# A change to a kernel

A Trainium2 kernel in Tile. Each change is traced through the code before it is run; then its result is given, and at the end why.

## The inputs

From the reference program:

~~~python
D_MODEL = 1024
BATCH = 1
SEQ = 1024
DEPTH = 1
CHUNK = 64
P_DIM = 256
SB_HEAD_DIM = 64
SB_WIDTH = 3 * D_MODEL // 8
SB_HEADS = SB_WIDTH // SB_HEAD_DIM
SB_QBLOCK = 128
ML_HEADS = 4
ML_WIDTH = 3 * D_MODEL // 8
ML_HEAD_DIM = ML_WIDTH // ML_HEADS
CONV_K = 4
SGU_WIDTH = D_MODEL - SB_WIDTH - ML_WIDTH
SGU_GROUPS = 4
SGU_GROUP_DIM = SGU_WIDTH // SGU_GROUPS
SGU_BLOCK = 128
IN_SPLITS = (SB_WIDTH, SB_WIDTH, SB_WIDTH, ML_WIDTH, ML_WIDTH, ML_WIDTH, ML_WIDTH, ML_HEADS, ML_HEADS, SGU_WIDTH, SGU_WIDTH)
N_IN = 3 * SB_WIDTH + 4 * ML_WIDTH + 2 * ML_HEADS + 2 * SGU_WIDTH
N_GROUPS = 4
EXPERTS_PER_GROUP = 8
N_EXPERTS = N_GROUPS * EXPERTS_PER_GROUP
TOP_K = 2
D_EXPERT = D_MODEL // 4
MOE_BLOCK = 512
EPS = 1e-6
kernel_name = "hymba_style_sb_mlstm_gmlp_hmoe_ple"
F32 = jnp.float32
~~~

The reference program's inputs, by name, type and shape:

~~~text
x: float32 [1, 1024, 1024]
p: float32 [1, 1, 1024, 256]
norm1_g: float32 [1, 1024]
w_in: float32 [1, 1024, 3208]
conv_w: float32 [1, 4, 768]
conv_b: float32 [1, 768]
igate_b: float32 [1, 4]
fgate_b: float32 [1, 4]
mnorm_g: float32 [1, 384]
sb_out_g: float32 [1, 384]
sgu_ln_g: float32 [1, 256]
sgu_ln_b: float32 [1, 256]
sgu_w: float32 [1, 4, 128, 128]
sgu_b: float32 [1, 4, 128]
sgu_out_g: float32 [1, 256]
w_out: float32 [1, 1024, 1024]
norm2_g: float32 [1, 1024]
router_gw: float32 [1, 1024, 4]
router_gb: float32 [1, 4]
router_ew: float32 [1, 1024, 32]
router_eb: float32 [1, 32]
w_gate: float32 [1, 32, 1024, 256]
w_up: float32 [1, 32, 1024, 256]
w_down: float32 [1, 32, 256, 1024]
ple_norm_g: float32 [1, 1024]
ple_gate_w: float32 [1, 1024, 1024]
ple_proj_w: float32 [1, 256, 1024]
final_g: float32 [1024]
~~~

## The kernel

This version passes the check below. Parts that the changes do not touch are left out, as marked.

~~~python
import math
from contextlib import ExitStack
import concourse.bass as bass
import concourse.tile as tile
from concourse import mybir
from concourse.bass import ds
from concourse.masks import make_identity
from concourse._compat import with_exitstack
F32 = mybir.dt.float32
F16 = mybir.dt.float16
I32 = mybir.dt.int32
AF = mybir.ActivationFunctionType
OP = mybir.AluOpType
AX = mybir.AxisListType
PSUM = bass.MemoryType.PSUM
DRAM = bass.MemoryType.DRAM
P = 128
S = 1024
D = 1024
NT = S // P
KT = D // P
EPS = 1e-6
SW = 64.0
ISW = 1.0 / SW
# ... lines 25 to 27 left out
HM = 4
DM = 96
WM = HM * DM
WU = 256
NG = 4
CQA, CKA, CVA = 0, 384, 768
CQB, CKB, CVB, COB = 1152, 1536, 1920, 2304
CUC = 2696
NE = 32
EPG = 8
DE = 256
CAP = 128
# ... lines 40 to 46 stand in the diff
                  sgu_ln_g, sgu_ln_b, sgu_w, sgu_b, sgu_out_g, w_out, norm2_g,
                  router_gw, router_gb, router_ew, router_eb, w_gate, w_up, w_down,
                  ple_norm_g, ple_gate_w, ple_proj_w, final_g, out, dbg=None, stop=99):
    nc = tc.nc
    dbg = dbg or {}
    def pool(c, name, bufs=1, side="left", space=None):
        kw = {"space": space} if space is not None else {"side": side, "reuse_waits": "tile"}
        return c.enter_context(tc.tile_pool(name=name, bufs=bufs, **kw))
    const = pool(ctx, "const")
    dram = pool(ctx, "dram", space=DRAM)
    ps = pool(ctx, "ps", 1, space=PSUM)
    small = pool(ctx, "small", 4)
    jk = const.tile([P, D], F16, name="jk")
    turn = {}
    def bank(which, name, dt=F32, n=512):
        i = turn.get(which, 0)
        turn[which] = i + 1
        b = which[i % len(which)]
        return ps.tile([P, n], dt, tag="b" + b, name=name)
# ... lines 66 to 70 left out
    def rsq(ms, n, cnt, name, tag):
        a = small.tile([P, n], F32, name=name + "a", tag=tag + "a")
        nc.vector.tensor_scalar(a, ms, 1.0 / cnt, EPS, op0=OP.mult, op1=OP.add)
        r = small.tile([P, n], F32, name=name + "r", tag=tag + "r")
        nc.gpsimd.tensor_tensor(r, a, nhalf[:, :n], op=OP.pow)
        return r
    def rnorm(src, n, name, tag):
        ms = small.tile([P, 1], F32, name=name, tag=tag + "m")
        nc.scalar.activation(jk[:, :n], src, AF.Square, accum_out=ms)
        return rsq(ms, 1, n, name, tag)
    def split(hi, lo, src, scale):
        nc.scalar.activation(hi, src, AF.Copy, scale=scale)
        nc.vector.scalar_tensor_tensor(lo, src, scale, hi, op0=OP.mult, op1=OP.subtract)
    def mm3(o, a, w, first, last):
        nc.tensor.matmul(o, a[0], w[0], start=first, stop=False)
        nc.tensor.matmul(o, a[0], w[1], start=False, stop=False)
        nc.tensor.matmul(o, a[1], w[0], start=False, stop=last)
# ... lines 88 to 90 left out
    ident = const.tile([P, P], F32, name="ident")
# ... lines 92 to 102 left out
    tri = const.tile([P, P], F16, name="tri")
# ... lines 104 to 106 left out
    ones = const.tile([P, P], F16, name="ones")
    nc.vector.memset(ones, 1.0)
    one1 = const.tile([P, 1], F32, name="one1")
    nc.vector.memset(one1, 1.0)
    gy = const.tile([P, D], F32, name="gy")
    COLS = const.tile([P, 4, NT, HM], F32, name="COLS")
    gates = const.tile([P, 2, NT, HM], F32, name="gates")
    vec = const.tile([P, 64], F32, name="vec")
    zqk = dram.tile([2 * WM, S], F32, name="zqk")
    zvb = dram.tile([S, HM * (DM + 1)], F32, name="zvb")
    zob = dram.tile([S, WM], F32, name="zob")
    zyc = dram.tile([S, WU], F32, name="zyc")
    mxd = dram.tile([NT * HM, P], F32, name="mxd")
# ... lines 120 to 125 stand in the diff
    hp = pool(cL, "hT")
# ... lines 127 to 133 stand in the diff
        wl = wp.tile([P, KT, NB], F16, name=name + "l", tag="wl")
        parts = []
        for k0 in range(0, KT, 2):
            st = wp.tile([P, 2, NB], F32, name=f"{name}s{k0}", tag="wst", bufs=3)
            o = 0
            for c0, cn in cols:
                nc.sync.dma_start(st[:, :, o:o + cn],
                                  w_in[0, k0 * P:(k0 + 2) * P, c0:c0 + cn].rearrange("(k q) n -> q k n", q=P))
                o += cn
            parts.append((wh[:, k0:k0 + 2, :n], wl[:, k0:k0 + 2, :n], st[:, :, :n]))
        return wh, wl, parts
    def split_w(W):
        lo = lambda h, l, st: nc.vector.scalar_tensor_tensor(l, st, SW, h, op0=OP.mult, op1=OP.subtract)
        for n, (h, l, st) in enumerate(W[2]):
            if n:
                lo(*W[2][n - 1])
            nc.scalar.activation(h, st, AF.Copy, scale=SW)
            yield
        lo(*W[2][-1])
    def proj(name, m, n, ops, halves=True):
        pz = bank("012", name)
        for k in range(KT):
            a, w = ops(k)
            mm3(pz[:m, :n], a, w, k == 0, k == KT - 1)
            if halves and k == KT // 2 - 1:
                yield None
        yield pz
    def projT(name, W, c0, m, half):
        sl = slice(half * 512, half * 512 + 512)
        return proj(name, m, 512, lambda k: ([w[:, k, c0:c0 + m] for w in W[:2]], (hTh[:, k, sl], hTl[:, k, sl])))
    def projN(name, W, n, t, halves=True):
        sl = slice(t * P, t * P + P)
        return proj(name, P, n, lambda k: ((hTh[:, k, sl], hTl[:, k, sl]), [w[:, k, :n] for w in W[:2]]), halves)
    cR = ExitStack()
# ... lines 168 to 179 stand in the diff
        sl = slice(half * 512, half * 512 + 512)
        if qp is not None:
            for q, R in ((0, A), (1, B)):
                nc.scalar.activation(QH[R, q, sl], qp[R], AF.Copy, scale=ISW)
            for q, R in ((0, A), (1, B)):
                nc.vector.scalar_tensor_tensor(QL[R, q, sl], qp[R], ISW, QH[R, q, sl], op0=OP.mult, op1=OP.subtract)
            yield
            for T in (QH, QL):
                nc.sync.dma_start(T[B, 0, sl], T[A, 0, sl])
                nc.sync.dma_start(T[A, 1, sl], T[B, 1, sl])
        else:
            for q, R in ((0, A), (1, B)):
                nc.scalar.activation(KS[R, q, sl], kp[R], AF.Copy, scale=ISW)
            for q, R, O in ((0, A, B), (1, B, A)):
                nc.vector.scalar_tensor_tensor(KS[O, q, sl], kp[R], ISW, KS[R, q, sl],
                                               op0=OP.mult, op1=OP.subtract)
    def proj_qk(j, W, QK, *halves):
        for half in halves:
# ... lines 198 to 204 stand in the diff
        g1 = xp.tile([P, D], F32, name="g1", bufs=1)
        vrow = xp.tile([64, P], F32, name="vrow", bufs=1)
        nc.vector.memset(vrow, 0.0)
        for t in range(NT):
            sl = slice(t * P, t * P + P)
            xt = xp.tile([P, D], F32, name=f"x{t}", tag="x")
            nc.sync.dma_start(xt, x[0, sl, :])
            if t == 0:
                nc.scalar.dma_start(g1, rows(norm1_g, D))
                WV = load_w("wv", [(CVA, WA)])
                for _ in split_w(WV):
                    pass
            if t == 1:
                W0 = load_w("w0", [(CQA, P), (CKA, P)])
                for _ in split_w(W0):
                    pass
            r = rnorm(xt, D, f"r1_{t}", "n1")
# ... lines 222 to 230 left out
            if t % 4 == 3:
                for mms, then in proj_qk(0, W0, QKS[0], t // 4):
                    *_, pz = mms
                    for _ in then(pz):
                        pass
# ... lines 236 to 239 left out
        for src, o, n in ((sb_out_g, 0, WA), (mnorm_g, WA, WM), (sgu_out_g, WA + WM, WU)):
            nc.gpsimd.dma_start(gy[:, o:o + n], rows(src, n))
        pv = bank("56", "pvec")
        nc.tensor.transpose(pv[:, :64], vrow, ident[:64, :64])
        nc.vector.tensor_copy(vec, pv[:, :64])
        nc.gpsimd.dma_start(lgb[:, 0], rows(sgu_ln_g, WU))
        nc.gpsimd.dma_start(lgb[:, 1], rows(sgu_ln_b, WU))
        sw = xp.tile([P, NG, P], F32, name="sw", bufs=1)
        nc.sync.dma_start(sw, sgu_w[0].rearrange("g t s -> t g s"))
        nc.vector.memset(sw[0:64, :, 64:128], 0.0)
        pt = bank("56", "psw")
# ... lines 251 to 257 stand in the diff
    def advance():
        for g in list(side):
            if next(g, side) is side:
                side.remove(g)
    def sgu(i):
        u, vt = uv[:, i, 0], uv[:, i, 1].rearrange("p (g d) -> p g d", g=NG)
        st = u2.tile([P, NG, 6], F32, name=f"st{i}", tag="st")
        mv = u2.tile([P, NG, 2], F32, name=f"mv{i}", tag="mv")
        for g in range(NG):
            nc.vector.bn_stats(st[:, g], vt[:, g])
            nc.vector.bn_aggr(mv[:, g], st[:, g])
        r = rsq(mv[:, :, 1], NG, 1.0, f"rs{i}", "sv")
        yield
        vn = u2.tile([P, NG, 64], F32, name=f"vn{i}", tag="vn")
        for g in range(NG):
# ... lines 273 to 303 left out
        live = []
# ... lines 305 to 318 left out
        nc.scalar.activation(zr, zr, AF.Exp, scale=-1.0)
# ... lines 320 to 337 left out
    def conv_out(pz, jj, half):
# ... lines 339 to 348 left out
        nc.vector.tensor_scalar(ca, cx_[:, 3:], cw(3), vec[:, 40 + jj:41 + jj], op0=OP.mult, op1=OP.add)
        nc.vector.scalar_tensor_tensor(ca, cx_[:, 2:2 + S], cw(2), ca, op0=OP.mult, op1=OP.add)
        yield
        for tp in (1, 0):
            nc.vector.scalar_tensor_tensor(ca, cx_[:, tp:tp + S], cw(tp), ca, op0=OP.mult, op1=OP.add)
        sg = ev.tile([P, S], F32, name=f"cs{jj}", tag="ca", bufs=3)
        nc.vector.tensor_scalar(sg, ca, -1.0, ZCLAMP, op0=OP.mult, op1=OP.min)
        yield
        nc.scalar.activation(sg, sg, AF.Exp)
        nc.scalar.activation(sg, sg, AF.Ln, bias=one1)
        nc.scalar.activation(sg, sg, AF.Exp, scale=-1.0)
        nc.gpsimd.tensor_tensor(ca, ca, sg, op=OP.mult)
        nc.sync.dma_start(zqk[jj * P:(jj + 1) * P, :], ca)
    def proj_conv(b, W):
        for j in range(3):
            for half in range(2):
                yield (projT(f"pc{3 * b + j}{half}", W, j * P, P, half),
# ... lines 366 to 379 stand in the diff
            nc.tensor.transpose(pt[:R, q * P:(q + 1) * P], gates[:, q].rearrange("p t h -> p (t h)"), ident)
        yield
        nc.vector.tensor_scalar(li, pt[:R, 0:P], gb[:, 0:1], None, op0=OP.add)
        nc.vector.tensor_scalar(lf, pt[:R, P:2 * P], gb[:, 1:2], None, op0=OP.add)
        nc.vector.tensor_scalar(ga, lf, -1.0, None, op0=OP.mult)
        nc.vector.tensor_tensor(ga, lf, ga, op=OP.min)
        yield
        nc.scalar.activation(ga, ga, AF.Exp)
        nc.scalar.activation(ga, ga, AF.Ln, bias=one1[:R])
        yield
        nc.vector.scalar_tensor_tensor(lf, lf, 0.0, ga, op0=OP.min, op1=OP.subtract)
        nc.vector.tensor_tensor_scan(m0, lf, li, -1e30, op0=OP.add, op1=OP.max)
        nc.vector.tensor_tensor_scan(ga, one1[:R].to_broadcast([R, P]), lf, 0.0, op0=OP.mult, op1=OP.add)
        yield
        pt = bank("012", "gre")
        nc.tensor.transpose(pt[0:1, 0:R], ga[:, P - 1:P], ident[:R, :R])
        nc.tensor.transpose(pt[0:1, R:2 * R], m0[:, P - 1:P], ident[:R, :R])
        yield
        be = mi[:, HM + R:2 * R + HM]
# ... lines 399 to 408 left out
        nc.vector.tensor_tensor(nm, ga, m0, op=OP.subtract)
# ... lines 410 to 413 left out
        nc.scalar.activation(e2, nm, AF.Exp, bias=gb[:, 3:4])
        nc.sync.dma_start(dcd, e2[:, P - 1:P])
        nc.scalar.activation(e3, m0, AF.Exp, scale=-1.0, bias=gb[:, 2:3])
# ... lines 417 to 422 left out
    class Step:
        def __init__(self, h, i):
            self.h, self.i, self.n = h, i, (i + 1) * P
        def scores(self):
            QH, QL, KS = QKS[self.h // 2]
# ... lines 428 to 455 left out
        def turned(self):
# ... lines 457 to 481 left out
        def finish(self):
            h, i = self.h, self.i
            nc.vector.tensor_reduce(ya[:, i, h * DA:(h + 1) * DA], self.pa.rearrange("p l d -> p d l"),
                                    axis=AX.X, op=OP.add)
# ... lines 486 to 493 left out
    def projections():
# ... lines 495 to 503 left out
        for _ in split_w(W):
            pass
        nxt, sp = None, []
        def run(groups, first):
            for g, (mms, then) in enumerate(groups):
                for pz in mms:
                    if pz is not None:
                        fresh.append(then(pz))
                    yield
                if g == first:
                    sp.append(split_w(nxt))
                    side.append(sp[0])
            for g in sp:
                for _ in g:
                    pass
# ... lines 519 to 525 stand in the diff
            W = nxt
    with tc.manual_schedule(engines=FOUR):
        todo = projections()
        NJ, NS, LAG = 88, HA * NT, 8
        steps = [Step(h, i) for h in range(HA) for i in (0, 7, 1, 6, 2, 5, 3, 4)]
        done = 0
        def stage(s, *fns):
            if 0 <= s < NS:
                for f in fns:
                    getattr(steps[s], f)()
        for s in range(NS + LAG):
            for g in fresh:
                if next(g, side) is not side:
                    side.append(g)
# ... lines 540 to 549 left out
            if done < want:
                next(todo)
                done += 1
            stage(s - 6, "values")
            while done < want:
                next(todo)
                done += 1
            stage(s - 4, "turned")
            stage(s, "scores")
        while side:
            advance()
# ... lines 561 to 566 stand in the diff
    wol = op_.tile([P, KT, D], F16, name="wol")
    g2 = op_.tile([P, D], F32, name="g2")
    wr = op_.tile([P, KT, 2, 36], F16, name="wr")
    rb = op_.tile([P, 36], F32, name="rb")
    cM = ExitStack()
    mp = pool(cM, "mp", 1, "right")
    m2 = pool(cM, "m2", 2, "right")
    DC = mp.tile([DM, NT, HM], F32, name="DC")
    Cst = mp.tile([DM, HM, DM + 1], F32, name="Cst")
    bc = lambda a, n: a.unsqueeze(2).to_broadcast([P, HM, n])
    v97 = lambda a: a[:, :HM * 97].rearrange("p (h d) -> p h d", d=97)
    class Rows:
        def __init__(self, c):
            self.c, self.sl = c, slice(c * P, c * P + P)
        def load_m(self):
            c, sl = self.c, self.sl
            self.qk = m2.tile([DM, 2 * HM, P], F32, name=f"qk{c}", tag="qk")
# ... lines 584 to 591 left out
        def load_o(self):
            t, sl = self.c, self.sl
            self.yc = o2.tile([P, WU], F32, name=f"ycl{t}", tag="ycl")
            nc.sync.dma_start(self.yc, zyc[sl, :])
            self.xt = o2.tile([P, D], F32, name=f"xr{t}", tag="xr")
            nc.sync.dma_start(self.xt, x[0, sl, :])
        def decay(self):
            for h in range(HM):
                nc.vector.scalar_tensor_tensor(self.WT[:, h], self.WT[:, h], COLS[:, 0, self.c, h:h + 1], wmask,
                                               op0=OP.add, op1=OP.min)
            nc.scalar.activation(self.WT, self.WT, AF.Exp)
        def scores(self):
            c, qk = self.c, self.qk
            pS = bank("2", f"pS{c}")
            for h in range(HM):
                nc.tensor.matmul(pS[:, h * P:(h + 1) * P], qk[:, HM + h], qk[:, h], start=True, stop=True)
            if c < NT - 1:
# ... lines 609 to 627 stand in the diff
                    nc.tensor.matmul(pi[:, h * 97:(h + 1) * 97], self.qk[:, h], Cst[:, h], start=True, stop=True)
                nc.vector.tensor_tensor(nd, v97(pi), bc(COLS[:, 2, c], DM + 1), op=OP.mult)
                nc.vector.tensor_tensor(nd, nd, v97(pn), op=OP.add)
            else:
                nc.vector.tensor_copy(nd, v97(pn))
            dn = small.tile([P, HM], F32, name=f"dn{c}", tag="dn")
            nc.vector.scalar_tensor_tensor(dn, nd[:, :, DM], -1.0, COLS[:, 3, c], op0=OP.mult, op1=OP.max)
            nc.vector.tensor_tensor(dn, dn, nd[:, :, DM], op=OP.max)
            rd = small.tile([P, HM], F32, name=f"rd{c}", tag="rd")
            nc.vector.reciprocal(rd, dn)
# ... lines 638 to 645 stand in the diff
                return
            pc = bank("3", f"pcs{c}")
            for h in range(HM):
                nc.tensor.matmul(pc[:DM, h * 97:(h + 1) * 97], self.kt[:, h * DM:(h + 1) * DM], self.vw[:, h],
                                 start=True, stop=True)
            if c == 0:
                nc.vector.tensor_copy(Cst, v97(pc[:DM]))
            else:
                for h in range(HM):
                    nc.vector.scalar_tensor_tensor(Cst[:, h], Cst[:, h], DC[:, c, h:h + 1], pc[:DM, h * 97:(h + 1) * 97],
# ... lines 656 to 664 stand in the diff
            self.yb = hf
            tap("y", lambda d: d[self.sl, WA:WA + WM], hf)
        def turned(self):
            t = self.c
            self.yT = o2.tile([P, 2, KT, P], F16, name=f"yT{t}", tag="yT")
            pts = []
            for a, y in enumerate((ya[:, t], self.yb)):
                pt = bank("67", f"yt{t}{a}")
                for b in range(3):
                    nc.tensor.transpose(pt[:, b * P:(b + 1) * P], y[:, b * P:(b + 1) * P], ident)
                nc.tensor.transpose(pt[:, 3 * P:], self.yc[:, a * P:(a + 1) * P], ident)
                pts.append(pt.rearrange("p (k t) -> p k t", t=P))
            for a, pt in enumerate(pts):
                split(self.yT[:, 0, 4 * a:4 * a + 4], self.yT[:, 1, 4 * a:4 * a + 4], pt, 1.0)
        def out_mm(self, nh):
            ns = slice(nh * 512, nh * 512 + 512)
            self.po = bank("01", f"po{self.c}{nh}")
            for j, k in enumerate(KMAP):
                mm3(self.po, (self.yT[:, 0, j], self.yT[:, 1, j]), (woh[:, k, ns], wol[:, k, ns]), j == 0, j == KT - 1)
        def residual(self, nh):
            t = self.c
            if nh == 0:
                self.h2 = o2.tile([P, D], F32, name=f"h2{t}", tag="h2")
            ns = slice(nh * 512, nh * 512 + 512)
            nc.vector.scalar_tensor_tensor(self.h2[:, ns], self.po, ISW, self.xt[:, ns], op0=OP.mult, op1=OP.add)
            if nh:
                nc.sync.dma_start(h2s[self.sl, :], self.h2)
                tap("h2", lambda d: d[self.sl, :], self.h2)
                self.r = rnorm(self.h2, D, f"ro{t}", "no")
        def normed(self):
            t = self.c
            nc.vector.scalar_tensor_tensor(self.xt, self.h2, self.r, g2, op0=OP.mult, op1=OP.mult)
            self.hl = o2.tile([P, 2, D], F16, name=f"hl{t}", tag="hl")
            nc.scalar.activation(self.hl[:, 0], self.xt, AF.Copy)
            eng = nc.vector if t == NT - 1 else nc.gpsimd
            eng.tensor_tensor(self.hl[:, 1], self.xt, self.hl[:, 0], op=OP.subtract)
# ... lines 701 to 707 stand in the diff
                    nc.tensor.transpose(pt[:, k * P:(k + 1) * P], self.hl[:, a, k * P:(k + 1) * P], identh)
                (nc.vector.tensor_copy if a else nc.scalar.copy)(self.hT[:, a], pt.rearrange("p (k t) -> p k t", t=P))
        def logits(self):
            t = self.c
            pr = bank("2", f"pr{t}")[:, :72].rearrange("p (a n) -> p a n", a=2)
            for k in range(KT):
                nc.tensor.matmul(pr.rearrange("p a n -> p (a n)"), self.hT[:, 0, k], wr[:, k].rearrange("p a n -> p (a n)"),
                                 start=(k == 0), stop=False)
                nc.tensor.matmul(pr[:, 0, :], self.hT[:, 1, k], wr[:, k, 0], start=False, stop=(k == KT - 1))
            ls = small.tile([P, 36], F32, name=f"ls{t}", tag="ls")
            nc.vector.tensor_reduce(ls, pr.rearrange("p a n -> p n a"), axis=AX.X, op=OP.add)
            lt = small.tile([P, 36], F32, name=f"lt{t}", tag="lt")
            nc.vector.scalar_tensor_tensor(lt, ls, ISW, rb, op0=OP.mult, op1=OP.add)
            tap("lg", lambda d: d[self.sl, :], lt)
            sm = self.sm = lambda n, name, dt=F32: small.tile([P, n], dt, name=f"{name}{t}", tag=name)
# ... lines 723 to 756 left out
        def slots(self):
# ... lines 758 to 777 left out
    T = [Rows(c) for c in range(NT)]
# ... lines 779 to 781 left out
    with tc.tile_pool(name="wos", bufs=2, side="right", reuse_waits="tile") as wos:
        for k0 in range(0, KT, 2):
            st = wos.tile([P, 2, D], F32, name=f"wos{k0}", tag="wos")
# ... lines 785 to 796 left out
        for a in range(4):
            nc.gpsimd.dma_start(tab.rearrange("(a q r) c -> a q r c", q=P, a=4)[a], fill)
    wi = op_.tile([P, 4], F32, name="wi")
    nc.gpsimd.iota(wi, pattern=[[-1, 4]], base=4, channel_multiplier=0, allow_small_or_imprecise_dtypes=True)
    ei = op_.tile([P, NE], F32, name="ei")
    nc.gpsimd.iota(ei, pattern=[[1, NE]], base=0, channel_multiplier=0, allow_small_or_imprecise_dtypes=True)
    vals = op_.tile([P, NT, 2, 4], I32, name="vals")
    for k in range(2):
        nc.gpsimd.iota(vals[:, :, k, 0], pattern=[[P, NT]], base=0, channel_multiplier=1)
        nc.gpsimd.iota(vals[:, :, k, 1], pattern=[[P, NT]], base=k * S, channel_multiplier=1)
    nc.gpsimd.memset(vals[:, :, :, 3:4], 0)
    vf32 = vals.bitcast(F32)
    Macc = op_.tile([P, NE], F16, name="Macc")
    nc.vector.memset(Macc, 0.0)
    sc = []
# ... lines 812 to 818 stand in the diff
            nc.sync.dma_start(st, w.rearrange("(k q) n -> q k n", q=P))
            g.append(st)
# ... lines 821 to 877 stand in the diff
                out=self.xg.rearrange("p a k n -> p (a k n)"), out_offset=None, in_=hn2s,
                in_offset=bass.IndirectOffsetOnAxis(ap=self.tb[:, 0:1], axis=0),
                bounds_check=S - 1, oob_is_err=False)
        def turned(self):
            self.xT = self.wx.tile([P, 2, KT, P], F16, name=f"xT{self.e}", tag="xT")
            for a in range(2):
                pt = bank("01", f"xt{self.e}{a}", F16, 1024)
                for k in range(KT):
                    nc.tensor.transpose(pt[:, k * P:(k + 1) * P], self.xg[:, a, k], identh)
                (nc.vector.tensor_copy if a else nc.scalar.copy)(self.xT[:, a], pt.rearrange("p (k t) -> p k t", t=P))
        def up(self):
            self.pg = bank("23", f"pg{self.e}")
            for k in range(KT):
                mm3(self.pg, (self.xT[:, 0, k], self.xT[:, 1, k]), (self.gw[0][:, k], self.gw[1][:, k]), k == 0, k == KT - 1)
        def act(self):
            sg_ = self.wx.tile([P, DE], F32, name=f"sgl{self.e}", tag="sgl")
            nc.scalar.activation(sg_, self.pg[:, :DE], AF.Silu, scale=ISW)
            self.hm = self.wx.tile([P, DE], F32, name=f"hm{self.e}", tag="hm")
            nc.vector.scalar_tensor_tensor(self.hm, self.pg[:, DE:], ISW, sg_, op0=OP.mult, op1=OP.mult)
        def hidden(self):
# ... lines 898 to 900 left out
            self.hT = self.wx.tile([P, 2, 2, P], F16, name=f"hT{self.e}", tag="hT")
            split(self.hT[:, 0], self.hT[:, 1], ph[:, :2 * P].rearrange("p (k t) -> p k t", t=P), 1.0)
        def down(self):
            self.pd = []
            for nh in range(2):
                ns = slice(nh * 512, nh * 512 + 512)
                pd = bank("56", f"pd{self.e}{nh}")
# ... lines 908 to 911 left out
        def scaled(self):
            self.yo = self.wx.tile([P, D], F32, name=f"yo{self.e}", tag="yo")
            for nh, pd in enumerate(self.pd):
                nc.scalar.activation(self.yo[:, nh * 512:nh * 512 + 512], pd, AF.Copy, scale=self.tb.bitcast(F32)[:, 2:3])
        def scatter(self):
            s_ = nc.gpsimd.indirect_dma_start(
                out=ys, out_offset=bass.IndirectOffsetOnAxis(ap=self.tb[:, 1:2], axis=0),
                in_=self.yo, in_offset=None, bounds_check=2 * S - 1, oob_is_err=False)
            if self.e != "o":
                for o in ysc:
                    tc.declare_no_dep(s_.ins, o.ins, reason="distinct rows")
                ysc.append(s_)
        def run(self):
            self.load()
            self.split_g(0)
            self.split_g(1)
            self.split_d()
# ... lines 929 to 966 stand in the diff
    over = nc.values_load(mxi, min_val=0, max_val=S)
    with tc.If(over > CAP):
        with tc.tile_pool(name="ovc", bufs=1, side="right") as ovc:
            with tc.For_i(0, NE) as e:
                with tc.For_i(1, S // CAP) as b:
                    n_e = nc.values_load(cnti[:, ds(e, 1)], min_val=0, max_val=S)
                    with tc.If(n_e > b * CAP):
                        tb = ovc.tile([P, 4], I32, name="tbo")
                        nc.gpsimd.dma_start(tb, tab.rearrange("(b q e) c -> b q e c", q=CAP, e=NE)[ds(b, 1), :, ds(e, 1), :]
                                            .rearrange("b q e c -> q (b e c)"))
# ... lines 977 to 992 stand in the diff
    def load_h3(t):
        h3 = hp3.tile([P, D], F32, name=f"h3{t}", tag="h3")
        nc.sync.dma_start(h3, h2s[t * P:(t + 1) * P, :])
        h3s.append(h3)
    nc.gpsimd.dma_start(fg, rows(final_g, D))
    nc.gpsimd.dma_start(g3, rows(ple_norm_g, D))
    E[0].gather()
    E[1].gather()
    with tc.manual_schedule(engines=FOUR):
        E[0].turned()
        for e in range(NE + 2):
# ... lines 1004 to 1007 left out
            if e:
                at_e(e + 1, "split_g", 0)
# ... lines 1010 to 1017 left out
            if e == NE - 2:
                pst = []
                for n in range(4):
                    st = wst.tile([P, KT, DE], F32, name=f"pgs{n}", tag="wst")
                    nc.sync.dma_start(st, ple_gate_w[0][:, n * DE:(n + 1) * DE].rearrange("(k q) n -> q k n", q=P))
                    pst.append(st)
# ... lines 1024 to 1026 left out
        for n in range(4):
            if n % 2 == 0:
                pg_.append([gpool.tile([P, KT, 2 * DE], F16, name=f"pg{a}{n}", tag=f"g{a}") for a in "hl"])
            cs = slice((n % 2) * DE, (n % 2 + 1) * DE)
            split(pg_[-1][0][:, :, cs], pg_[-1][1][:, :, cs], pst[n], SW)
    c4.close()
    g5 = pool(ctx, "g5", 2, "right")
    class Gate:
        def __init__(self, t):
            self.t, self.sl = t, slice(t * P, t * P + P)
        def load(self):
            t = self.t
# ... lines 1039 to 1044 stand in the diff
            for a in range(2):
                nc.vector.tensor_tensor(self.h3, self.h3, self.y0[:, a], op=OP.add)
            tap("h3", lambda d: d[self.sl, :], self.h3)
            self.r = rnorm(self.h3, D, f"rg{self.t}", "n3")
        def norm(self):
            self.hn = g5.tile([P, D], F32, name=f"hn{self.t}", tag="hn")
            nc.vector.scalar_tensor_tensor(self.hn, self.h3, self.r, g3, op0=OP.mult, op1=OP.mult)
        def turned(self):
            t = self.t
            self.hT = g5.tile([P, 2, KT, P], F16, name=f"h3T{t}", tag="h3T")
            for k0 in range(0, KT, 4):
                pt = bank("01", f"h3t{t}{k0}")
                for k in range(4):
                    nc.tensor.transpose(pt[:, k * P:(k + 1) * P], self.hn[:, (k0 + k) * P:(k0 + k + 1) * P], ident)
                split(self.hT[:, 0, k0:k0 + 4], self.hT[:, 1, k0:k0 + 4], pt.rearrange("p (k t) -> p k t", t=P), 1.0)
        def mm(self, nh):
            if nh == 0:
                self.gt = g5.tile([P, D], F32, name=f"gt{self.t}", tag="gt")
            self.pg = bank("2356", f"pgt{self.t}{nh}")
            for k in range(KT):
                mm3(self.pg, (self.hT[:, 0, k], self.hT[:, 1, k]), (pg_[nh][0][:, k], pg_[nh][1][:, k]), k == 0, k == KT - 1)
# ... lines 1066 to 1072 stand in the diff
            nc.vector.scalar_tensor_tensor(self.gt, self.h3, r, fg, op0=OP.mult, op1=OP.mult)
            nc.sync.dma_start(out[0, self.sl, :], self.gt)
    G = [Gate(t) for t in range(NT)]
    def at_g(t, f, *a):
        if 0 <= t < NT:
            getattr(G[t], f)(*a)
    G[0].load()
    G[1].load()
    with tc.manual_schedule(engines=FOUR):
        at_g(0, "add")
        at_g(0, "norm")
        at_g(0, "turned")
        at_g(1, "add")
        at_g(1, "norm")
        for t in range(NT + 1):
# ... lines 1088 to 1101 left out
def kernel(**inputs):
# ... lines 1103 to 1109 left out
    for name in _INS:
        a = _np.ascontiguousarray(inputs[name])
        arrays[f"in_{name}_dram"] = a
        args.append(nc.dram_tensor(f"in_{name}_dram", a.shape, _mybir.dt.from_np(a.dtype), kind="ExternalInput").ap())
    for i, (shape, dtype) in enumerate(_OUTS):
        dt = _mybir.dt.from_np(_np.dtype(dtype))
        args.append(nc.dram_tensor(f"out_{i}_dram", shape, dt, kind="ExternalOutput").ap())
# ... lines 1117 to 1121 left out
~~~

## The check

Each version is built for the chip and then run in the instruction-level simulator with its race detector on. The run must end, and the outputs must be finite and agree with the reference within bounds. A version can fail by a data race, a semaphore race, a deadlock, NaN or inf, wrong values, a read of memory that it has not written, or a refusal by the build. The simulator fills memory that was never written with NaN and refuses most reads of bytes that still belong to an earlier tile. Tile gives a tile its slot at its first write; tiles of one tag take their slots in the order in which the code first writes them, while other ready work may be reordered; a deadlock over slots is found when the kernel is built.

## Change 1, to the kernel above

~~~diff
--- before.py
+++ after.py
@@ -40,7 +40,7 @@
 BIG = 1 << 20
 ZCLAMP = 40.0
 NB = WM + 8
-NWST = 6
+NWST = 5
 FOUR = {mybir.EngineType.PE, mybir.EngineType.Activation, mybir.EngineType.DVE, mybir.EngineType.Pool}
 @with_exitstack
 def hybrid_kernel(ctx, tc, x, p, norm1_g, w_in, conv_w, conv_b, igate_b, fgate_b, mnorm_g, sb_out_g,
@@ -120,6 +120,7 @@
     dcd = dram.tile([NT * HM, 1], F32, name="dcd")
     hn2s = dram.tile([S, 2 * D], F16, name="hn2s")
     h2s = dram.tile([S, D], F32, name="h2s")
+    pps = dram.tile([S, D], F32, name="pps")
     tab = dram.tile([S * NE, 4], I32, name="tab")
     ys = dram.tile([2 * S, D], F32, name="ys")
     cL = ExitStack()
@@ -127,7 +128,6 @@
     hTh = hp.tile([P, KT, S], F16, name="hTh")
     hTl = hp.tile([P, KT, S], F16, name="hTl")
     wp = pool(cL, "wp", 2)
-    ev = pool(cL, "ev", 2)
     def load_w(name, cols):
         n = sum(c[1] for c in cols)
         wh = wp.tile([P, KT, NB], F16, name=name + "h", tag="wh")
@@ -168,12 +168,14 @@
     yap = pool(cR, "yap", 1, "right")
     ya = yap.tile([P, NT, WA], F32, name="ya")
     cA = ExitStack()
+    su = pool(cA, "su", 1, "right")
+    uv = su.tile([P, NT, 2, WU], F32, name="uv")
+    lgb = su.tile([P, 2, WU], F32, name="lgb")
+    swT = su.tile([P, NG, P], F32, name="swT")
+    qkp = pool(cA, "qkp", 1, "right")
+    at = pool(cA, "at", 2, "right")
     vp = pool(cA, "vp", 1, "right")
     V = vp.tile([P, NT, HA, 2, DA], F16, name="V")
-    lgb = vp.tile([P, 2, WU], F32, name="lgb")
-    swT = vp.tile([P, NG, P], F32, name="swT")
-    uv = vp.tile([P, NT, 2, WU], F32, name="uv")
-    qkp = pool(cA, "qkp", 2, "right")
     def qk_out(QK, qp, kp, half):
         QH, QL, KS = QK
         A, B = slice(0, 64), slice(64, 128)
@@ -198,7 +200,8 @@
             yield projT(f"pq{j}{half}", W, 0, P, half), lambda pz: qk_out(QK, pz, None, half)
             yield projT(f"pk{j}{half}", W, P, P, half), lambda pz: qk_out(QK, None, pz, half)
     def qk_tiles(j):
-        return [qkp.tile([P, 2, S], F16, name=f"{n}{j}", tag=n) for n in ("QH", "QL", "KS")]
+        return [qkp.tile([P, 2, S], F16, name=f"{n}{j}", tag=f"{n}{j % 2}") for n in ("QH", "QL", "KS")]
+    spare = qk_tiles(1)
     QKS = [qk_tiles(0)]
     with ExitStack() as cx:
         xp = pool(cx, "xp", 3, "right")
@@ -251,7 +254,7 @@
         for g in range(NG):
             nc.tensor.transpose(pt[:, g * P:(g + 1) * P], sw[:, g, :], ident)
         nc.vector.tensor_copy(swT, pt.rearrange("p (g t) -> p g t", t=P))
-    at = pool(cA, "at", 2, "right")
+    ev = pool(cL, "ev", 2)
     u2 = pool(cA, "u2", 2, "right")
     side = []
     fresh = []
@@ -366,14 +369,14 @@
                        lambda pz: conv_out(pz, 3 * b + j, half))
     def gate_rows():
         R = NT * HM
-        gr = vp.tile([R, 5, P], F32, name="gr")
+        gr = su.tile([R, 5, P], F32, name="gr")
         li, lf, ga, m0, nm = (gr[:, n] for n in range(5))
         e1, e2, e3 = lf, ga, m0
-        gb = vp.tile([R, 4], F32, name="gb")
+        gb = su.tile([R, 4], F32, name="gb")
         for n, b in ((0, igate_b), (1, fgate_b)):
             nc.sync.dma_start(gb[:, n:n + 1], bass.AP(tensor=b.tensor, offset=b.offset, ap=[[0, NT], [1, HM], [1, 1]]))
         nc.vector.memset(gb[:, 2:3], 0.5 * math.log(DM))
-        mi = vp.tile([1, 2 * R + HM], F32, name="mi")
+        mi = su.tile([1, 2 * R + HM], F32, name="mi")
         nc.vector.memset(mi[:, 0:HM], 0.0)
         pt = bank("012", "grt")
         for q in range(2):
@@ -519,7 +522,7 @@
             sp.clear()
         for n, job in enumerate(jobs):
             if n in (0, 3):
-                QKS.append(qk_tiles(len(QKS)))
+                QKS.append(qk_tiles(2) if n else spare)
             groups = job[2](W)
             nxt = load_w(*jobs[n + 1][:2]) if n + 1 < len(jobs) else None
             yield from run(groups, 0 if nxt else -1)
@@ -561,6 +564,7 @@
     cA.close()
     cL.close()
     wst = pool(ctx, "wst", NWST)
+    gpool = pool(ctx, "gpool", 2)
     cO = ExitStack()
     op_ = pool(cO, "op", 1, "right")
     woh = op_.tile([P, KT, D], F16, name="woh")
@@ -609,19 +613,19 @@
                 pk = bank("3", f"pkt{c}")
                 for h in range(HM):
                     nc.tensor.transpose(pk[:, h * DM:(h + 1) * DM], qk[:, HM + h], ident[:DM, :DM])
-            self.Pm = m2.tile([P, HM, P], F32, name=f"Pm{c}", tag="Pm")
+            self.Pm = m2.tile([P, HM, P], F32, name=f"Pm{c}", tag="Pm", bufs=1)
             nc.vector.tensor_tensor(self.Pm, pS.rearrange("p (h t) -> p h t", t=P), self.WT, op=OP.mult)
             if c < NT - 1:
-                self.kt = m2.tile([P, HM * DM], F32, name=f"kt{c}", tag="kt")
+                self.kt = m2.tile([P, HM * DM], F32, name=f"kt{c}", tag="kt", bufs=1)
                 nc.scalar.activation(self.kt, pk[:, :HM * DM], AF.Copy)
-                self.vw = m2.tile([P, HM, DM + 1], F32, name=f"vw{c}", tag="vw")
+                self.vw = m2.tile([P, HM, DM + 1], F32, name=f"vw{c}", tag="vw", bufs=1)
                 nc.gpsimd.tensor_tensor(self.vw, self.va, bc(COLS[:, 1, c], DM + 1), op=OP.mult)
         def reads(self):
             c = self.c
             pn = bank("4", f"pn{c}")
             for h in range(HM):
                 nc.tensor.matmul(pn[:, h * 97:(h + 1) * 97], self.Pm[:, h], self.va[:, h], start=True, stop=True)
-            nd = m2.tile([P, HM, DM + 1], F32, name=f"nd{c}", tag="nd")
+            nd = m2.tile([P, HM, DM + 1], F32, name=f"nd{c}", tag="nd", bufs=1)
             if c:
                 pi = bank("5", f"pi{c}")
                 for h in range(HM):
@@ -638,8 +642,9 @@
             self.hh = m2.tile([P, HM, DM], F32, name=f"hh{c}", tag="hh")
             nc.vector.tensor_tensor(self.hh, nd[:, :, 0:DM], bc(rd, DM), op=OP.mult)
             tap("hb_raw", lambda d: d[self.sl, :].rearrange("q (h d) -> q h d", d=DM), self.hh)
-            self.sq = m2.tile([P, HM, DM], F32, name=f"jkm{c}", tag="jkm")
-            nc.gpsimd.tensor_tensor(self.sq, self.hh, self.hh, op=OP.mult)
+            self.ms = small.tile([P, HM], F32, name=f"msm{c}", tag="ms4")
+            for h in range(HM):
+                nc.scalar.activation(jk[:, :DM], self.hh[:, h], AF.Square, accum_out=self.ms[:, h:h + 1])
         def state(self):
             c = self.c
             if c == NT - 1:
@@ -656,9 +661,7 @@
                                                    op0=OP.mult, op1=OP.add)
         def gated(self):
             c, hh = self.c, self.hh
-            ms = small.tile([P, HM], F32, name=f"msm{c}", tag="ms4")
-            nc.vector.tensor_reduce(ms, self.sq, axis=AX.X, op=OP.add)
-            r = rsq(ms, HM, DM, f"rm{c}", "nm")
+            r = rsq(self.ms, HM, DM, f"rm{c}", "nm")
             hf = hh.rearrange("p h d -> p (h d)")
             nc.vector.tensor_tensor(hf, hf, self.sg, op=OP.mult)
             nc.vector.tensor_tensor(hh, hh, bc(r, DM), op=OP.mult)
@@ -701,7 +704,7 @@
             nc.sync.dma_start(hn2s[self.sl, :], self.hl.rearrange("p a n -> p (a n)"))
         def hidden(self):
             t = self.c
-            self.hT = o2.tile([P, 2, KT, P], F16, name=f"h2T{t}", tag="h2T")
+            self.hT = o2.tile([P, 2, KT, P], F16, name=f"h2T{t}", tag="h2T", bufs=1)
             for a in range(2):
                 pt = bank("67", f"h2t{t}{a}", F16, 1024)
                 for k in range(KT):
@@ -812,7 +815,7 @@
     o2 = pool(cM, "o2", 2, "right")
     T[0].load_o()
     T[1].load_o()
-    def load_e(e, wg, wu, wd):
+    def load_e(wst, e, wg, wu, wd):
         g = []
         for a, w in enumerate((wg, wu)):
             st = wst.tile([P, KT, DE], F32, name=f"gst{e}{a}", tag="wst")
@@ -821,57 +824,19 @@
         st = wst.tile([P, 2, D], F32, name=f"dst{e}", tag="wst")
         nc.sync.dma_start(st, wd.rearrange("(k q) n -> q k n", q=P))
         return g, st
-    def at_(c, f, *a):
-        if 0 <= c < NT:
-            getattr(T[c], f)(*a)
-    with tc.manual_schedule(engines=FOUR):
-        at_(0, "decay")
-        for s in range(NT + 5):
-            at_(s - 3, "residual", 1)
-            at_(s, "scores")
-            at_(s - 1, "turned")
-            at_(s - 2, "out_mm", 0)
-            at_(s - 3, "normed")
-            at_(s - 5, "slots")
-            at_(s, "reads")
-            at_(s - 4, "hidden")
-            at_(s - 2, "residual", 0)
-            at_(s - 2, "out_mm", 1)
-            at_(s, "state")
-            at_(s, "gated")
-            at_(s + 1, "decay")
-            at_(s - 4, "logits")
-            at_(s + 2, "load_m")
-            at_(s + 2, "load_o")
-    cnt = const.tile([1, NE], F32, name="cnt")
-    mxi = const.tile([1, 1], I32, name="mxi")
-    cnti = const.tile([1, NE], I32, name="cnti")
-    pcn = bank("2", "pcn")[:, :NE]
-    nc.tensor.matmul(pcn, ones, Macc, start=True, stop=True)
-    nc.vector.tensor_copy(cnt, pcn[0:1])
-    mxc = const.tile([1, 1], F32, name="mxc")
-    nc.vector.tensor_reduce(mxc, cnt, axis=AX.X, op=OP.max)
-    nc.vector.tensor_copy(cnti, cnt)
-    nc.vector.tensor_copy(mxi, mxc)
-    tabs = const.tile([P, NE, 4], I32, name="tabs")
-    nc.gpsimd.dma_start(tabs, tab[0:P * NE].rearrange("(q e) c -> q e c", e=NE))
-    cM.close()
-    cO.close()
-    cR.close()
     ysc = []
     class Expert:
-        def __init__(self, e, w, tb, xg, g, wx, wd):
-            self.e, self.tb, self.xg, self.g, self.wx, self.wd = e, tb, xg, g, wx, wd
-            self.w = w
+        def __init__(self, e, w, wst, g, wx=None, tb=None, xg=None):
+            self.e, self.w, self.wst, self.g, self.wx, self.tb, self.xg = e, w, wst, g, wx, tb, xg
         def load(self):
-            self.st = load_e(self.e, *self.w)
+            self.st = load_e(self.wst, self.e, *self.w)
         def split_g(self, a):
             if a == 0:
                 self.gw = [self.g.tile([P, KT, 2 * DE], F16, name=f"g{p_}{self.e}", tag=f"g{p_}") for p_ in "hl"]
             cs = slice(a * DE, (a + 1) * DE)
             split(self.gw[0][:, :, cs], self.gw[1][:, :, cs], self.st[0][a], SW)
         def split_d(self):
-            self.dw = [self.wd.tile([P, 2, D], F16, name=f"d{p_}{self.e}", tag=f"d{p_}") for p_ in "hl"]
+            self.dw = [self.wx.tile([P, 2, D], F16, name=f"d{p_}{self.e}", tag=f"d{p_}") for p_ in "hl"]
             split(self.dw[0], self.dw[1], self.st[1], SW)
         def gather(self):
             nc.gpsimd.indirect_dma_start(
@@ -929,38 +894,98 @@
             self.gather()
             for f in (self.turned, self.up, self.act, self.hidden, self.down, self.scaled, self.scatter):
                 f()
-    gp = pool(ctx, "gp", 1, "right")
-    pps = gp.tile([P, NT, D], F32, name="pps")
-    gpool = pool(ctx, "gpool", 2, "right")
-    hp3 = pool(ctx, "hp3", 3, "right")
-    fg = hp3.tile([P, D], F32, name="fg", bufs=1)
-    g3 = hp3.tile([P, D], F32, name="g3", bufs=1)
-    E = [Expert(e, (w_gate[0, e], w_up[0, e], w_down[0, e]), tabs[:, e], None, gpool, None, None) for e in range(NE)]
+    E = [Expert(e, (w_gate[0, e], w_up[0, e], w_down[0, e]), wst, gpool) for e in range(NE)]
     pst = wst.tile([P, 2, D], F32, name="pjs", tag="wst")
     nc.sync.dma_start(pst, ple_proj_w[0].rearrange("(k q) n -> q k n", q=P))
     E[0].load()
     E[1].load()
-    with tc.tile_pool(name="pj", bufs=2, side="right", reuse_waits="tile") as pj:
-        pw = gpool.tile([P, 2, 2, D], F16, name="pj", tag="gh")
-        pw = (pw[:, 0], pw[:, 1])
-        split(pw[0], pw[1], pst, SW)
+    pw = gpool.tile([P, 2, 2, D], F16, name="pj", tag="gh")
+    def ple_proj(t):
+        pt_ = o2.tile([P, 2 * P], F32, name=f"pp{t}", tag="ycl")
+        nc.sync.dma_start(pt_, p[0, 0, t * P:(t + 1) * P, :])
+        ptr = bank("4", f"ptr{t}")
+        for k in range(2):
+            nc.tensor.transpose(ptr[:, k * P:(k + 1) * P], pt_[:, k * P:(k + 1) * P], ident)
+        pT = o2.tile([P, 2, 2, P], F16, name=f"pT{t}", tag="ycl")
+        split(pT[:, 0], pT[:, 1], ptr[:, :2 * P].rearrange("p (k t) -> p k t", t=P), 1.0)
+        yield
+        po_ = o2.tile([P, D], F32, name=f"ppo{t}", tag="h2")
+        for nh in range(2):
+            ns = slice(nh * 512, nh * 512 + 512)
+            pd = bank("35", f"ppd{t}{nh}")
+            for k in range(2):
+                mm3(pd, (pT[:, 0, k], pT[:, 1, k]), (pw[:, 0, k, ns], pw[:, 1, k, ns]), k == 0, k == 1)
+            nc.scalar.activation(po_[:, ns], pd, AF.Copy, scale=ISW)
+        nc.sync.dma_start(pps[t * P:(t + 1) * P, :], po_)
+        yield
+    def ple_all():
+        g = [ple_proj(t) for t in range(NT)]
+        next(g[0])
         for t in range(NT):
-            sl = slice(t * P, t * P + P)
-            pt_ = pj.tile([P, 256], F32, name=f"pp{t}", tag="pp")
-            nc.sync.dma_start(pt_, p[0, 0, sl, :])
-            ptr = bank("4", f"ptr{t}")
-            for k in range(2):
-                nc.tensor.transpose(ptr[:, k * P:(k + 1) * P], pt_[:, k * P:(k + 1) * P], ident)
-            pT = pj.tile([P, 2, 2, P], F16, name=f"pT{t}", tag="pT")
-            split(pT[:, 0], pT[:, 1], ptr[:, :2 * P].rearrange("p (k t) -> p k t", t=P), 1.0)
-            for nh in range(2):
-                ns = slice(nh * 512, nh * 512 + 512)
-                pd = bank("56", f"ppd{t}{nh}")
-                for k in range(2):
-                    mm3(pd, (pT[:, 0, k], pT[:, 1, k]), (pw[0][:, k, ns], pw[1][:, k, ns]), k == 0, k == 1)
-                nc.scalar.activation(pps[:, t, ns], pd, AF.Copy, scale=ISW)
-    E[0].split_g(0)
-    E[0].split_g(1)
+            if t + 1 < NT:
+                next(g[t + 1])
+            next(g[t])
+            yield
+    def at_(c, f, *a):
+        if 0 <= c < NT:
+            getattr(T[c], f)(*a)
+    with tc.manual_schedule(engines=FOUR):
+        at_(0, "decay")
+        ple = ple_all()
+        for s in range(NT + 5):
+            at_(s - 3, "residual", 1)
+            at_(s, "scores")
+            at_(s - 1, "turned")
+            if s == 3:
+                split(pw[:, 0], pw[:, 1], pst, SW)
+            at_(s - 2, "out_mm", 0)
+            at_(s - 3, "normed")
+            if s >= NT + 3:
+                next(ple)
+                next(ple)
+            at_(s - 5, "slots")
+            at_(s, "reads")
+            at_(s - 4, "hidden")
+            at_(s - 2, "residual", 0)
+            at_(s - 2, "out_mm", 1)
+            at_(s, "state")
+            at_(s, "gated")
+            at_(s + 1, "decay")
+            if s >= NT + 1:
+                next(ple)
+            at_(s - 4, "logits")
+            at_(s + 2, "load_m")
+            at_(s + 2, "load_o")
+            if s == 5:
+                E[0].split_g(0)
+            if s == 6:
+                E[0].split_g(1)
+        for _ in ple:
+            pass
+    cnt = const.tile([1, NE], F32, name="cnt")
+    mxi = const.tile([1, 1], I32, name="mxi")
+    cnti = const.tile([1, NE], I32, name="cnti")
+    pcn = bank("2", "pcn")[:, :NE]
+    nc.tensor.matmul(pcn, ones, Macc, start=True, stop=True)
+    nc.vector.tensor_copy(cnt, pcn[0:1])
+    mxc = const.tile([1, 1], F32, name="mxc")
+    nc.vector.tensor_reduce(mxc, cnt, axis=AX.X, op=OP.max)
+    nc.vector.tensor_copy(cnti, cnt)
+    nc.vector.tensor_copy(mxi, mxc)
+    tabs = const.tile([P, NE, 4], I32, name="tabs")
+    nc.gpsimd.dma_start(tabs, tab[0:P * NE].rearrange("(q e) c -> q e c", e=NE))
+    cM.close()
+    cO.close()
+    cR.close()
+    hp3 = pool(ctx, "hp3", 3, "right")
+    fg = hp3.tile([P, D], F32, name="fg", bufs=1)
+    g3 = hp3.tile([P, D], F32, name="g3", bufs=1)
+    c4 = ExitStack()
+    xgp = pool(c4, "xgp", 1, "right")
+    NX = 3
+    xgs = [xgp.tile([P, 2, KT, P], F16, name=f"xg{i}") for i in range(NX)]
+    for xg in xgs:
+        nc.vector.memset(xg, 0.0)
     def at_e(e, f, *a):
         if 0 <= e < NE:
             getattr(E[e], f)(*a)
@@ -977,16 +1002,10 @@
                         xg = ovc.tile([P, 2, KT, P], F16, name="xgo")
                         nc.gpsimd.memset(xg, 0.0)
                         sq = lambda w: w[0, ds(e, 1)].rearrange("o k n -> (o k) n")
-                        Expert("o", (sq(w_gate), sq(w_up), sq(w_down)), tb, xg, ovc, ovc, ovc).run()
-    c4 = ExitStack()
-    xgp = pool(c4, "xgp", 1, "right")
+                        Expert("o", (sq(w_gate), sq(w_up), sq(w_down)), ovc, ovc, ovc, tb, xg).run()
     wx = pool(c4, "wx", 2, "right")
-    NX = 3
-    xgs = [xgp.tile([P, 2, KT, P], F16, name=f"xg{i}") for i in range(NX)]
-    for xg in xgs:
-        nc.gpsimd.memset(xg, 0.0)
     for e in range(NE):
-        E[e].xg, E[e].wx, E[e].wd = xgs[e % NX], wx, wx
+        E[e].tb, E[e].xg, E[e].wx = tabs[:, e], xgs[e % NX], wx
     E[0].split_d()
     E[1].split_g(0)
     h3s = []
@@ -1039,6 +1058,8 @@
             if t >= 3:
                 load_h3(t)
             self.h3 = h3s[t]
+            self.pq = g5.tile([P, D], F32, name=f"pq{t}", tag="pq", bufs=3)
+            nc.sync.dma_start(self.pq, pps[self.sl, :])
             self.y0 = g5.tile([P, 2, D], F32, name=f"y0{t}", tag="y0", bufs=3)
             nc.sync.dma_start(self.y0, ys.rearrange("(k s) n -> s k n", k=2)[self.sl])
         def add(self):
@@ -1066,7 +1087,7 @@
         def gate(self, nh):
             ns = slice(nh * 512, nh * 512 + 512)
             nc.scalar.activation(self.gt[:, ns], self.pg, AF.Tanh, scale=0.5 * ISW)
-            nc.vector.scalar_tensor_tensor(self.gt[:, ns], self.gt[:, ns], 1.0, pps[:, self.t, ns], op0=OP.add, op1=OP.mult)
+            nc.vector.scalar_tensor_tensor(self.gt[:, ns], self.gt[:, ns], 1.0, self.pq[:, ns], op0=OP.add, op1=OP.mult)
             nc.vector.scalar_tensor_tensor(self.h3[:, ns], self.gt[:, ns], 0.5, self.h3[:, ns], op0=OP.mult, op1=OP.add)
         def out(self):
             r = rnorm(self.h3, D, f"rf{self.t}", "n4")
~~~

### Trace

1. The diff in order:
   - `NWST` 6→5. New DRAM tile `pps`.
   - Pool `ev` is opened after `xp` closes. `uv`, `lgb`, `swT`, `gr`, `gb`, `mi` move to a new pool `su`. `at` is opened before `vp`.
   - `qkp` has bufs=1 with tags `QH0/QH1` and so on, plus `spare`.
   - `gpool` moves to the left side, early.
   - `Pm`, `kt`, `vw`, `nd`, `h2T` go to bufs=1.
   - Head squares move from Pool plus a DVE reduce to ACT `accum_out`.
   - `Expert` has a new signature. The PLE projection moves into the manual block, on tags `ycl`, `h2`, banks 4, 3, 5.
   - `E[0].split_g` moves into that block. The `xgs` memset moves to DVE, before the `If`.
   - The overflow expert stages in `ovc`. `Gate` loads `pq` from `pps`.

2. `qkp`. Does `qk_tiles(2)` overwrite live data? Its tags are `QH0`, `QL0`, `KS0`, one slot each, held by tile set 0. The first write waits for the release of set 0, read by heads 0 and 1. The earlier two-slot tag also gave the third set the slot of the first to finish. `QKS.append(qk_tiles(2) if n else spare)` gives `QKS[1]` at n=0 and `QKS[2]` at n=3. `spare` has its own tags, so its early `tile()` call takes no slot from set 0.

3. Pool order. The right stack is `yap`, `su`, `qkp`, `at`, `vp`, then `xp` opened and closed, then `u2`. `cA.close()` unwinds it down to `yap`, last-in first-out. `ev` sits on the left above `wp`, both in `cL`. The printed user of `ev` is `conv_out`, which is called later. Lines 222 to 230 and 236 to 239 are left out, so an earlier use cannot be excluded there. During `xp`, `at` is added and `ev` removed. The size of `at` is in left-out lines, so that total cannot be formed.

4. Single buffers. In iteration s, `scores(s)` writes `Pm`, `kt`, `vw`; `reads(s)` consumes `Pm`; `state(s)` consumes `kt`, `vw`. `scores(s+1)` comes after all of these. `nd` lives inside `reads`. `h2T` is written in `hidden(s-4)` and read in `logits(s-4)`, the same iteration. Each release precedes the next first write in the manual order, so no slot cycle forms.

5. Squares. `nc.scalar.activation(jk[:, :DM], self.hh[:, h], AF.Square, accum_out=self.ms[:, h:h + 1])` runs for h=0..3, and so writes all four columns of `ms`. The operands are SBUF and legal on ACT. `gated` reads `self.ms` through `rsq`, then overwrites `hh` on DVE; Tile orders both. The junk is F16 and overflows only for |hh| above about 256; `hh` is numerator over `max(|n|, floor)`, so that size is improbable. The sum is kept in F32.

6. `wst` with 5 slots. First-write order: `pjs`, E0 gst0, gst1, dst, E1 gst0, gst1, dst, which is seven. Does the sixth DMA block the queue? It needs the slot of `pjs`, released by `split(pw[:, 0], pw[:, 1], pst, SW)` at s=3. That split sits behind earlier ACT work, which needs loads such as `load_o(2)` on `nc.sync`. If SP kept strict code order, the sixth DMA would stand in front of those loads and a cycle would close. `FOUR` holds PE, Activation, DVE and Pool only, so SP is not manually ordered. Ready loads of other tags may pass the unready one. The seventh waits for E0 gst0, read at s=5. No cycle.

7. Later use of `wst`. After `E[0].split_d()` and `E[1].split_g(0)`, E1 gst1 and dst remain, 2 slots, plus 3 for the next expert is 5. At the end the four `pgs` tiles fit in 5. Releases of the last expert do not depend on them. The loop's load lines are left out.

8. Overflow expert. `load_e(self.wst, ...)` uses `ovc`, bufs=1, for three tiles of tag `wst`. Is this a deadlock? gst0 is written by DMA and read by `split_g(0)`, which needs only gst0; then gst1, `split_g(1)`, then dst. The three DMAs wait in that order and the consumers run in that order, and the block is outside any manual schedule. It closes. Arguments `("o", w, ovc, ovc, ovc, tb, xg)` match `(e, w, wst, g, wx, tb, xg)`.

9. PLE generator count. `next(ple)` at s≥9 gives s=9,10,11,12, four. Two more at s=11 and at s=12 give four. The total of 8 matches the eight yields, and `for _ in ple` finishes it. Each `ple_proj` is advanced exactly twice.

10. Tag `ycl`, two slots of 1024 bytes. `yc` 7 is last read in `turned(7)` at s=8. At s=9: pt_0 slot A, pT0 slot B, A freed by the transposes. pt_1 takes A, and its transposes free A before the split writes pT1, which takes A while pT0 in B is still live. `next(g[0])` reads pT0 and frees B. Then pt_2 in B, pT2 in B, pT1 live in A. The last trip holds only pT7. A fixed rotation would want B for pT1, but slots come from those that are free at the first write. No hang.

11. Tag `h2`. At s=9 `residual(6, 1)` and `normed(6)` finish tile 6; `residual(7, 0)` opens tile 7; po_0 takes the slot of tile 6 after its store. At s=10 `normed(7)` precedes po_1. Closed.

12. Banks. ptr uses bank 4 and ppd banks 3 and 5, from s=9; `scores`, `reads` and `state` end at s=7. `logits` uses 2, `hidden` 67, `out_mm` 01. Each tag has one tile at a time. Each `ppd` matmul group owns its bank, with `start` on its first matmul, which meets the zero-region rule in the Trainium skill's PSUM page.

13. `gpool`: `pw` holds one `gh` slot from s=3, E0 gh takes the other at s=5, and E1 gh needs the slot of `pw` after the PLE ends. `E[1].split_g(0)` comes after the block. `pw` is 8 KiB, the same as gh. `split` fills both halves before any `mm3` reads.

14. `pps` rows are stored at `t * P` by DMA, all before `Gate.load` in code. The DRAM tile is tracked like `h2s`, so the load waits for completion. `pq` has 3 buffers, as `y0` has. `gate` reads `self.pq[:, ns]` from SBUF on DVE, which is legal.

15. Space in the row block: `wst` 40, `gpool` 32, `ya` 12, `woh`/`wol` 32, `g2` and `wr` about 5, `o2` about 38, `m2` about 28, constants and small about 15 or more: near 200 of about 208 KiB. Left-out tiles prevent a byte total. `Pm`, `kt`, `vw`, `nd` and `h2T` shrink here. The sum shows no overflow. The Gate phase adds `pq` 12 KiB and drops 32 KiB.

16. DVE `memset(xg)` fills the three `xgs` tiles before the gathers, and the `E[e].tb` slices exist before use.

17. Weighing: no fault is certain. The riskiest accesses are pT1 in tag `ycl`, closed by free-slot assignment after the transposes of pt_1, and the sixth `wst` DMA, closed by SP being outside `FOUR`. The remaining doubt is SBUF space. The forecast is a pass.

Verdict before the run: it passes the check (chance of passing: 77 in 100).

### Result

The version passed the check.

## Why change 1 passed

A near version deadlocked:

~~~text
DeadlockException: Deadlock detected!
Tile gh1_7107 (needed by I-7109, InstActivation from kernel.py::82) is waiting for a slot of tag 'gh' of pool 'gpool' (bufs=2); all of that tag's slots are held by gh0_5694, pj_4765.
Tile pp2_6562 (needed by I-6563, InstDMACopy from kernel.py::906) is waiting for a slot of tag 'ycl' of pool 'o2' (bufs=2); all of that tag's slots are held by pT0_6427, pT1_6435.
Tile ppd01_6447 (needed by I-6448, InstMatmult from kernel.py::85) is waiting for a slot of tag 'b1' of pool 'ps' (bufs=1); all of that tag's slots are held by po71_6397.
If the tiles on a line above must be live at the same time, raise bufs= for their tag or give some of them another tag.
[cut]
~~~

From that version to this one (the hunks that bear on the fault; 5 others are left out):

~~~diff
--- before.py
+++ after.py
@@ -914,5 +913,5 @@
         for nh in range(2):
             ns = slice(nh * 512, nh * 512 + 512)
-            pd = bank("01", f"ppd{t}{nh}")
+            pd = bank("35", f"ppd{t}{nh}")
             for k in range(2):
                 mm3(pd, (pT[:, 0, k], pT[:, 1, k]), (pw[:, 0, k, ns], pw[:, 1, k, ns]), k == 0, k == 1)
~~~

The place that could most easily have broken is the bank choice of the projection added at the end of trip s=9. There `out_mm(7, 0)` writes bank 0, `residual(7, 0)` drains it, and `out_mm(7, 1)` writes `po71` into bank 1. Bank 1 is drained only by `at_(s - 3, "residual", 1)` at s=10.

The near version had `pd = bank("01", f"ppd{t}{nh}")`. Its `ppd00` could take bank 0, but `ppd01` waited for `po71`, as the message says. By the code, `next(ple)` stands before `at_(s - 4, "logits")`. PE stops at `ppd01`, so the logits matmuls of tile 5 never issue. The DVE reduce of those logits stands before `residual(7, 1)` in the manual order, so bank 1 is never freed.

The other two message lines likely follow from this. `pT0` is held because `ppd01` must still read it, so `pp2` gets no `ycl` slot. `pj` is held for the remaining projections, so `gh1` gets no slot.

The line that keeps this version right is `pd = bank("35", f"ppd{t}{nh}")`. Bank 3 was last used by tile 6 and bank 5 by `pi7` at s=7, and both were drained before s=9. The deciding rule comes from the code and the message: a one-slot bank tag must be released by work that does not stand behind another engine's wait on matmuls that the manual order places after the tag's next first write.

On a chip. No chip run of this version is shown, and a pass in the simulator leaves that open.

The trace in hindsight. The forecast was right. Step 12 decides it: it puts `ppd` on banks 3 and 5, idle after s=7, and leaves `out_mm` on 01. It does not work out the bank-1 cycle, and step 17 ranks other places as riskiest. The result settles the builder-dependent doubts: the sixth `wst` load of step 6, the overflow staging of step 8 as far as the build goes, and the `ycl` rotation of step 10. The message agrees with step 10: `pT0` and `pT1` hold both slots when `pp2` asks. Steps 3, 7 and 15 rest partly on left-out lines; space is settled by the pass. Step 6 also leans on SP being free to reorder.

To carry over. When matmul work is inserted into a manually scheduled pipeline, find for each PSUM bank it takes the instruction that drains the previous tile. Check that this drain stands before the insertion, and not behind another engine's wait on matmuls that come after it.
